# A change to a kernel

A Trainium2 kernel in raw Bass. Each change is traced through the code before it is run; then its result is given, and at the end why.

## The inputs

From the reference program:

~~~python
D_MODEL = 1024
BATCH = 1
SEQ = 512
DEPTH = 2
N_CONV_LAYERS = DEPTH // 2
N_ATTN_LAYERS = DEPTH - N_CONV_LAYERS
CONV_WIDTH = 3
HEAD_DIM = 64
N_HEADS = D_MODEL // HEAD_DIM
BRANCHES = ((128, 1), (512, 4), (2048, 16))
N_BRANCHES = len(BRANCHES)
Q_WIDTH = N_BRANCHES * N_HEADS * HEAD_DIM
D_FF = -(-8 * D_MODEL // (3 * 256)) * 256
ROPE_THETA = 10000.0
RMS_EPS = 1e-6
NEG_INF = -1e30
DEPTH_2 = 1
D_MIX = D_MODEL
N_Q_HEADS = 8
N_KV_HEADS = 2
Q_PER_KV = N_Q_HEADS // N_KV_HEADS
D_ATTN = N_Q_HEADS * HEAD_DIM
D_CONV = D_MIX - D_ATTN
CONV_WIDTH_2 = 31
WINDOW = 128
BLOCK = 128
N_BUCKETS = 32
MAX_EXACT = N_BUCKETS // 2
MAX_DISTANCE = 128
D_FF_2 = int(math.ceil(8 * D_MODEL / 3 / 256) * 256)
EPS = 1e-6
D_Q = N_Q_HEADS * HEAD_DIM
D_KV = N_KV_HEADS * HEAD_DIM
D_IN = D_Q + 2 * D_KV + 2 * D_CONV
_drawn_inputs = setup_inputs
def setup_inputs(seed=0):
    out = dict(first_inputs(seed))
    for name, value in second_inputs(seed + 1).items():
        if name != "x":
            out[name + "_2"] = value
    return out
def setup_inputs(seed=0):
    import zlib
    import numpy as np
    out = dict(_drawn_inputs(seed))
    spreads = {}
    factors = {'ffn_post_g_2': 3.055, 'conv_dw_b_2': 3.68, 'conv_ln_b_2': 7.568, 'attn_sinks_2': 8.0}
    for name, (base, spread) in spreads.items():
        noise = np.random.default_rng([zlib.crc32(name.encode()), seed]).standard_normal(out[name].shape)
        drawn = base * np.exp(spread * noise) if base else spread * noise
        out[name] = __import__('jax').numpy.asarray(drawn.astype(out[name].dtype))
    for name, factor in factors.items():
        out[name] = (out[name] * factor).astype(out[name].dtype)
    return out
~~~

## The kernel

This version passes the check below. Parts that the changes do not touch are left out, as marked.

~~~python
import itertools
import math
from contextlib import ExitStack
import numpy as np
import concourse.bass as bass
from concourse import mybir
F32 = mybir.dt.float32
F32R = mybir.dt.float32r
BF16 = mybir.dt.bfloat16
I32 = mybir.dt.int32
ACT = mybir.ActivationFunctionType
ALU = mybir.AluOpType
AX = mybir.AxisListType
P = 128
S = 512
# ... lines 16 to 19 left out
HD = 64
HALF = HD // 2
EPS = 1e-6
NEG = -1e30
# ... lines 24 to 27 left out
PE_BLOCK = CB - 1
# ... lines 29 to 64 left out
CDB = CDW + TAPS2 * CB
LNG = CDB + CB
# ... lines 67 to 70 left out
LAST_ROWS = [None, FFN_A - 1, QKV - 1, FFN_B - 1, IN2 - 1, FFN_C - 1, UNITS - 1]
PI_CLAMP = 3.1415925
TWO_PI_1, TWO_PI_2, TWO_PI_3 = 6.28125, 1.9350051879882812e-3, 3.0199159819567528e-7
class SelfOrder:
# ... lines 75 to 82 left out
    def wait(self, back=0):
        self.eng.wait_ge(self.sem, self.value(back))
    def link(self, ins):
        self.mark(ins)
        self.wait()
# ... lines 88 to 99 left out
GROUP_STEPS = [(pair, names) for pair in range(2) for names in PAIR_STEPS]
def interleaved(units, chunks):
    done = 0
    for n, (pair, names) in enumerate(GROUP_STEPS):
        for name in names:
            yield "step", pair, name
# ... lines 106 to 113 left out
def program(nc, x_t, pos, w_all, par, par2, masks, ident_c, zr_c, rel, onehot, skew, out_t):
    ctx = ExitStack()
    with ctx:
        cursor = [-(-nc.sbuf_base // 32) * 32]
        def sb(name, shape, dt=F32, at=None):
# ... lines 119 to 130 left out
        x_hi = sb("x_hi", [P, KC, S], F32R)
        x_lo = sb("x_lo", [P, KC, S], F32R)
        region = cursor[0]
        ff_hi = sb("ff_hi", [P, FC, S], F32R)
        ff_lo = sb("ff_lo", [P, FC, S], F32R)
        cursor[0] += 2048
        K16 = KC * S * 4
        y = sb("y", [P, KC, S], at=region)
        mix_hi = sb("mix_hi", [P, KC, S], F32R, at=region + K16)
        mix_lo = sb("mix_lo", [P, KC, S], F32R, at=region + 2 * K16)
        tail = region + 3 * K16
        u1 = sb("u1", [P, 2, S + 2], at=tail)
        cg = sb("cg", [P, 2, S], at=tail + 4160)
        cv = sb("cv", [P, 2, S], at=tail + 4160 + 4096)
        o_t = sb("o_t", [P, KC, S], at=region)
        qk = sb("qk", [P, 12, S], at=tail)
        qk_next = sb("qk_next", [P, 12, S], at=region + K16)
        turned = sb("turned", [P, 4, S], at=region + K16 + 12 * S * 4)
        v_at = tail + 12 * S * 4
        v1s = [sb(f"v1s{b}", [P, 4, 2, 3 * HD], at=v_at + b * 4 * 2 * 3 * HD * 4) for b in range(3)]
        p2s = [sb(f"p2s{n}", [P, 8, 256], at=region + 8192 * n) for n in range(2)]
        q2 = sb("q2", [P, 4, S], at=tail)
        k2 = sb("k2", [P, S], at=tail + 8192)
        v2 = sb("v2", [P, 4, P], at=tail + 8192 + 2048)
        u2_at = tail + 8192 + 4096
        u2 = sb("u2", [P, CB, S + 32], at=u2_at)
        c2_at = u2_at + CB * (S + 32) * 4
        c2 = sb("c2", [P, CB, S], at=c2_at)
        bias2 = sb("bias2", [P, 8, 256], at=c2_at + CB * S * 4)
        par2_s = sb("par2_s", [P, P2COLS], at=c2_at + CB * S * 4 + 8192)
        work_at = cursor[0]
        work = sb("work", [P, 6, S])
        r_pre = sb("r_pre", [P, S])
        cos_t = sb("cos_t", [P, S])
        sin_t = sb("sin_t", [P, S])
        par_s = sb("par_s", [P, PCOLS])
        mask_b = sb("mask_b", [P, 3 * P], BF16)
        ident = sb("ident", [P, P])
        ident_b = sb("ident_b", [P, P], BF16)
        zr = sb("zr", [P, P + 3])
        ones = sb("ones", [P, P])
        eps_t = sb("eps_t", [P, 1])
        r_col = sb("r_col", [P, 8])
        st = sb("st", [P, 96])
        ACC, TMP, RQ = 0, 3, 5
# ... lines 176 to 181 stand in the diff
                                      st[:, 32:40], st[:, 40:72], st[:, 72:80])
        nm2s, l2s, es2s = [[st[:, at + 8 * n:at + 8 * n + 8] for n in range(2)] for at in (0, 16, 32)]
        nsink, rl2 = st[:, 48:56], st[:, 56:64]
        ln_squares = p2s[0]
        PADDED = TAPS2 - 1 + S
        u_hi = sb("u_hi", [P, PADDED], F32R, at=region + K16 + 4 * S * 4)
        u_lo = sb("u_lo", [P, PADDED], F32R, at=region + 2 * K16 + 4 * S * 4)
        rel_s = sb("rel_s", [P, 8], at=region)
        onehot_s = sb("onehot_s", [P, 384], at=region + 64)
        erow = sb("erow", [P, 384], at=region + 2048)
        pos_i = sb("pos_i", [P, S], I32, at=region + 4096)
        ang = sb("ang", [P, S], at=region + 6144)
        turn = sb("turn", [P, S], I32, at=region + 8192)
        mask_f = sb("mask_f", [P, 3 * P], at=region + 10240)
        bank = [ctx.enter_context(nc.psum_tensor(f"bank{i}", [P, S], F32)) for i in range(8)]
        w_landed = [sem(f"w_landed{p}") for p in range(2)]
        w_rounded = sem("w_rounded")
        w_split = sem("w_split")
        unit_done = sem("unit_done")
        evac = sem("evac")
        first_landed = [sem(f"first_landed{n}") for n in range(PIECES)]
        first_rounded = sem("first_rounded")
        first_split = sem("first_split")
        par_loaded = sem("par_loaded")
        tables_loaded = sem("tables_loaded")
        par2_loaded = sem("par2_loaded")
        skew_written = sem("skew_written")
        bias_loaded = sem("bias_loaded")
        out_written = sem("out_written")
        consts_ready = sem("consts_ready")
        casts_ready = sem("casts_ready")
        y_done = sem("y_done")
        y_copied = sem("y_copied")
        ysq_done = sem("ysq_done")
        yacc_done = sem("yacc_done")
        ystat_done = sem("ystat_done")
        yr_ready = sem("yr_ready")
        h_ready = sem("h_ready")
        xhi_done = sem("xhi_done")
        x_ready = sem("x_ready")
        xsq_done = sem("xsq_done")
        xacc_done = sem("xacc_done")
        xstat_done = sem("xstat_done")
        xr_ready = sem("xr_ready")
        mixf_ready = sem("mixf_ready")
# ... lines 227 to 240 left out
        at_scores = sem("at_scores")
        at_negmax = sem("at_negmax")
        at_exp = sem("at_exp")
# ... lines 244 to 248 left out
        at_trans = sem("at_trans")
        at_ptcopy = sem("at_ptcopy")
        at_av = sem("at_av")
        at_rl = sem("at_rl")
        at_out = sem("at_out")
# ... lines 254 to 290 left out
        PRE_GAIN = [G_MIX_PRE, G_FFN_PRE, None, G_FFN_PRE + KC, G2_MIX_PRE, G2_FFN_PRE]
# ... lines 292 to 302 left out
        def pair_count(group, pair, per, n):
            return per * (2 * group + pair) + n
        V0_BANKS = (bank[2], bank[3])
        V12_BANKS = (bank[0], bank[1], bank[4], bank[5])
        def score_bank(group, it, a):
            return bank[a if group < 3 else 2 * (it % 2) + a]
# ... lines 309 to 311 left out
        def _(sp):
            sp.dma_start(par_s[:], par).then_inc(par_loaded, 16)
            for n in range(PIECES):
                part, rows = piece(n), slice(2 * n, 2 * n + 2)
                for p in range(2):
                    sp.dma_start(w_raw[p][:, part], w_all[p][:, part]).then_inc(first_landed[n], 16)
# ... lines 318 to 349 left out
        def _(act):
# ... lines 351 to 357 left out
            def round_parts(u, parts, last):
                p = u % 2
                for part, g in parts:
                    ins = nc.scalar.activation(w_hi[p][:, part], w_raw[p][:, part], ACT.Copy,
                                               scale=1.0 if g is None else g)
                if last:
# ... lines 364 to 369 left out
            def rstd(stat, out, width, ready):
                order.link(nc.scalar.activation(out, stat, ACT.Ln, bias=eps_t[:], scale=1.0 / width))
                nc.scalar.activation(out, out, ACT.Exp, scale=-0.5).then_inc(ready, 1)
# ... lines 373 to 384 left out
            def pre_norm_block(t, m):
                scale = 1.0 if PRE_GAIN[t] is None else gain(PRE_GAIN[t] + m)
                nc.scalar.activation(x_hi[:, m, :], h[:, m, :], ACT.Copy, scale=scale).then_inc(xhi_done, 1)
# ... lines 388 to 391 left out
            def pre_norm_rstd(t):
                round_unit(LAST_ROWS[t] + 3 if t else 2)
                act.wait_ge(xstat_done, t + 1)
                rstd(bank[3][:], r_pre[:], D, xr_ready)
# ... lines 396 to 400 left out
            def ffn(u0, ev, n, sil):
                def pair(l, i=None, first=False):
# ... lines 403 to 413 left out
                pair(0, first=True)
                with act.Fori(0, (FC - 2) // 4) as i:
                    pair(2, i)
                    pair(4, i)
            def down(u0):
                with act.Fori(0, 4) as i:
                    for l in range(2):
                        round_unit(u0 + l + 2, i, 2)
                for l in (8, 9):
                    if u0 + l + 2 < UNITS:
                        round_unit(u0 + l + 2)
            act.wait_ge(par_loaded, 16)
            act.wait_ge(consts_ready, 2)
            for n in range(PIECES):
                act.wait_ge(first_landed[n], 16 * 3)
                for p in range(2):
                    ins = nc.scalar.activation(w_hi[p][:, piece(n)], w_raw[p][:, piece(n)], ACT.Copy)
                    if n == PIECES - 1:
                        ins.then_inc(w_rounded, 1)
                    elif p:
                        ins.then_inc(first_rounded, 1)
                for m in (2 * n, 2 * n + 1):
                    pre_norm_block(0, m)
            pre_norm_rstd(0)
            for l in range(12):
                if l == 5:
                    for n, dst in enumerate((sin_t, cos_t)):
                        act.wait_ge(angle_ready, n + 1)
                        nc.scalar.activation(dst[:], (work[:, 4, :], work[:, 5, :])[n], ACT.Sin).then_inc(trig_done, 1)
                if l % 3 == 2:
                    for m in range(2):
                        b = 2 * (l // 3) + m
                        act.wait_ge(mixf_ready, b + 1)
                        nc.scalar.activation(mix_hi[:, b, :], cg[:, m, :], ACT.Copy).then_inc(mixhi_done, 1)
                if l:
                    round_unit(l + 2)
            for l in range(3):
                round_unit(CONV_OUT + l + 2)
            post_norm(1)
            pre_norm(1)
            ffn(FFN_A, EV_FFN_A, 0, 0)
            down(DOWN_A)
            post_norm(2)
            pre_norm(2)
            def attend(group, pair, name):
                def cnt(per, n):
# ... lines 460 to 481 stand in the diff
                elif name == "V3":
                    for a in range(2):
                        act.wait_ge(at_av, cnt(16, 15 + a))
                        l_rows = slice(HD, P) if a == 0 else slice(0, HD)
                        o_rows = slice(0, HD) if a == 0 else slice(HD, P)
                        nc.scalar.activation(ln_l[o_rows, a, :], bank[6 + a][l_rows, :], ACT.Ln).then_inc(at_rl, 1)
                        act.wait_ge(at_rl, cnt(4, 2 * a + 1))
                        nc.scalar.activation(ln_l[o_rows, a, :], ln_l[o_rows, a, :], ACT.Exp,
                                             scale=-1.0).then_inc(at_rl, 1)
            def move_qk(group):
                act.wait_ge(rope_done, 6 * group + 6)
                for half in range(2):
                    for j in range(4):
                        at = 64 * (j % 2) + 32 * half
                        act.dma_start(qk[at:at + 32, j // 2::2, :],
                                      qk_next[32 * j:32 * j + 32, half::2, :]).then_inc(qk_moved, 16)
            nc.scalar.preload_act_table_set("natural_log_exp_and_others")
            for lam in range(1, GROUP - 2):
                round_unit(QKV + lam + 2)
            move_qk(0)
            for g in range(1, 4):
                u0 = QKV + GROUP * g
                round_unit(u0)
                for kind, x, step in interleaved(6, 16):
                    if kind == "step":
                        attend(g - 1, x, step)
                    elif kind == "chunk" and step < 4:
                        round_piece(u0 + x + 1, step)
                round_unit(u0 + 7)
                move_qk(g)
                round_unit(u0 + 8)
            def mix_hi_block(b):
                act.wait_ge(at_out, 2 * b + 3)
                nc.scalar.activation(mix_hi[:, b, :], o_t[:, b, :], ACT.Copy).then_inc(mixhi_done, 1)
            act.wait_ge(qk_moved, MOVE * 4)
            for n, (pair, names) in enumerate(GROUP_STEPS):
                for name in names:
                    attend(3, pair, name)
                if 1 <= n < 7:
                    mix_hi_block(n - 1)
                elif n in (8, 11):
                    round_unit(ATT_OUT + (n == 11))
            for b in (6, 7):
                mix_hi_block(b)
# ... lines 526 to 545 left out
            def exponentials(t):
# ... lines 547 to 549 left out
                for hh in range(8):
                    nc.scalar.activation(x[:, hh, lo:256], x[:, hh, lo:256], ACT.Exp,
                                         bias=nm2s[t % 2][:, hh:hh + 1],
                                         accum_out=l2s[t % 2][:, hh:hh + 1]).then_inc(b_exp, 1)
                nc.scalar.activation(es2s[t % 2], es2s[t % 2], ACT.Exp).then_inc(b_exp, 1)
# ... lines 555 to 560 left out
            for t in range(4):
# ... lines 562 to 564 left out
                for hh in range(4, 8):
                    act.wait_ge(b_exp, 9 * t + hh + 1)
                    nc.scalar.activation(x[:, hh, lo:256], x[:, hh, lo:256], ACT.Copy,
                                         scale=rl2[:, hh:hh + 1]).then_inc(b_prob, 1)
                if t == 3:
                    act.wait_ge(ln_sum, 1)
                    nc.scalar.activation(work[:, 4, :], bank[0][:], ACT.Copy, scale=1.0 / C2).then_inc(ln_mean, 1)
# ... lines 572 to 583 left out
                elif t == 2:
                    act.wait_ge(unit_done, DIAG2 + 2)
                    nc.scalar.activation(c2[:, PE_BLOCK, :], bank[7][:], ACT.Identity,
                                         bias=par2_s[:, CDB + PE_BLOCK:CDB + PE_BLOCK + 1]).then_inc(pe_conv_taken, 1)
# ... lines 588 to 601 left out
            for b in range(CB):
                act.wait_ge(ln_scaled, b + 1)
                nc.scalar.activation(c2[:, b, :], c2[:, b, :], ACT.Silu, bias=par2_s[:, LNB + b:LNB + b + 1],
                                     scale=par2_s[:, LNG + b:LNG + b + 1]).then_inc(z_done, 1)
# ... lines 606 to 625 left out
        def _(dve):
# ... lines 627 to 636 left out
            def rest_parts(u, parts, last):
                p = u % 2
                for part, g in parts:
                    hi = w_hi[p][:, part].bitcast(F32)
                    if g is None:
                        ins = v.tensor_tensor(w_lo[p][:, part], w_raw[p][:, part], hi, ALU.subtract)
                    else:
                        ins = v.scalar_tensor_tensor(w_lo[p][:, part], w_raw[p][:, part], g, hi,
                                                     ALU.mult, ALU.subtract)
                if last:
# ... lines 647 to 656 left out
            def xadd(t, m):
# ... lines 658 to 662 left out
                v.tensor_tensor(work[:, ACC, :], work[:, ACC, :], work[:, 1 + m % 2, :], ALU.add).then_inc(xacc_done, 1)
            def post_norm(t):
                last = LAST_ROWS[t]
                for m in range(KC):
                    if m < KC - 1:
                        dve.wait_ge(y_done, 7 * (t - 1) + m + 1)
                    else:
                        dve.wait_ge(unit_done, last + 1)
                    if t != 5:
                        v.tensor_copy(y[:, m, :], bank[m][:]).then_inc(y_copied, 1)
                    elif m < 4:
                        v.tensor_copy(y[:, m, :], bank[OUT2_BANK[m]][:]).then_inc(y_copied, 1)
                    else:
                        dve.wait_ge(part_saved, m - 3)
                        v.tensor_tensor(y[:, m, :], y[:, m, :], bank[OUT2_BANK[m]][:], ALU.add).then_inc(y_copied, 1)
                    if m >= 2:
# ... lines 679 to 681 left out
                        v.tensor_tensor(work[:, ACC, :], work[:, ACC, :], work[:, 1 + (m - 1) % 2, :],
                                        ALU.add).then_inc(yacc_done, 1)
                if last + 2 < UNITS:
                    rest_unit(last + 1)
                    rest_unit(last + 2)
                dve.wait_ge(yr_ready, t)
            def residual(t, m):
# ... lines 689 to 693 left out
                v.tensor_tensor(h[:, m, :], h[:, m, :], work[:, TMP + m % 2, :], ALU.add).then_inc(h_ready, 1)
# ... lines 695 to 706 left out
            def scaled(dst, src, r=None):
                return v.tensor_tensor(dst, src, r_pre[:] if r is None else r, ALU.mult)
# ... lines 709 to 711 left out
            def ffn(u0, ev, t, sil):
                def pair(l, i=None, first=False):
# ... lines 714 to 735 left out
                pair(0, first=True)
                with dve.Fori(0, (FC - 2) // 4) as i:
                    order.enter(i, 2)
                    pair(2, i)
                    pair(4, i)
# ... lines 741 to 747 left out
            for n in range(PIECES):
                for p in range(2):
                    if n == PIECES - 1:
                        dve.wait_ge(w_rounded, p + 1)
                    elif p == 0:
# ... lines 753 to 757 left out
                    elif p:
# ... lines 759 to 766 left out
            v.tensor_copy(mask_b[:], mask_f[:]).then_inc(casts_ready, 1)
            v.tensor_copy(ident_b[:], ident[:]).then_inc(casts_ready, 1)
            dve.wait_ge(b_row, 1)
            v.tensor_copy(erow[0:8, :], bank[2][0:8, 0:384]).then_inc(b_rowcopied, 1)
            def rotary_angles():
                order.link(v.tensor_copy(work[:, 3, :], pos_i[:]))
                order.link(v.tensor_scalar(ang[:], work[:, 3, :], gain(INV_FREQ), None, ALU.mult))
                for n in range(2):
                    r = work[:, 4 + n, :]
                    order.link(v.tensor_scalar(turn[:], ang[:], 1.0 / (2 * math.pi), 0.25 * n, ALU.mult, ALU.add))
                    src = ang[:]
                    for part in (TWO_PI_1, TWO_PI_2, TWO_PI_3):
                        order.link(v.scalar_tensor_tensor(r, turn[:], -part, src, ALU.mult, ALU.add))
                        src = r
                    order.link(v.tensor_scalar(r, r, 0.5 * math.pi * n, PI_CLAMP, ALU.add, ALU.min))
                    v.tensor_scalar(r, r, -PI_CLAMP, None, ALU.max).then_inc(angle_ready, 1)
            order.link(v.memset(u1[:, :, 0:2], 0.0))
            dve.wait_ge(xr_ready, 1)
            for l in range(12):
# ... lines 786 to 790 left out
                if l % 3 == 0:
                    if l == 0:
                        order.link(v.tensor_tensor(work[:, 2, :], r_pre[:], r_pre[:], ALU.mult))
# ... lines 794 to 799 left out
                elif l % 3 == 1:
# ... lines 801 to 809 left out
                    for tap in range(TAPS1):
                        for m in range(2):
                            w = gain(CONVW + tap * KC + 2 * g3 + m)
                            src = u1[:, m, tap:tap + S]
                            if tap == 0:
                                ins = v.tensor_scalar(cv[:, m, :], src, w, None, ALU.mult)
                            else:
                                order.wait(1)
                                ins = v.scalar_tensor_tensor(cv[:, m, :], src, w, cv[:, m, :], ALU.mult, ALU.add)
# ... lines 819 to 846 left out
            transition(2)
            dve.wait_ge(xr_ready, 3)
            v.tensor_tensor(cos_t[:], cos_t[:], r_pre[:], ALU.mult)
            order.mark(v.tensor_tensor(sin_t[:], sin_t[:], r_pre[:], ALU.mult))
            dve.wait_ge(rcol_ps, 1)
            v.tensor_copy(r_col[:], bank[2][:, 0:8]).then_inc(rcol_ready, 1)
            v.memset(cm, 0.0).then_inc(at_out, 1)
            for b in range(3):
                order.mark(v.memset(v1s[b][:, :, :, HD:2 * HD], 1.0))
            order.wait()
            dve.wait_ge(rcol_ready, 1)
            def rotate_first(lam, b, group):
                f = 1.0 if lam % 2 else HD ** -0.5
                if group or lam:
                    dve.wait_ge(rope_done, 6 * group + lam)
                v.scalar_tensor_tensor(turned[:, 0, :], b[0][:], f, cos_t[:], ALU.mult, ALU.mult)
                return v.scalar_tensor_tensor(turned[:, 3, :], b[0][:], f, sin_t[:], ALU.mult, ALU.mult)
            def rotate_second(lam, b, group):
                br, is_k = lam // 2, lam % 2
                f = 1.0 if is_k else HD ** -0.5
                dst = [qk_next[:, 4 * br + 2 * is_k + n, :] for n in range(2)]
                if br:
                    dst = [d.rearrange("p (r n) -> p n r", r=4) for d in dst]
                def seen(slot):
                    t_ = turned[:, slot, :]
                    return t_.rearrange("p (n r) -> p n r", r=4) if br else t_
                v.scalar_tensor_tensor(turned[:, 1, :], b[1][:], f, sin_t[:], ALU.mult, ALU.mult)
                v.scalar_tensor_tensor(turned[:, 2, :], b[1][:], f, cos_t[:], ALU.mult, ALU.mult).then_inc(evac, 1)
                dve.wait_ge(evac, EV_QKV + EV_GROUP * group + lam + 1)
                v.tensor_tensor(dst[0], seen(0), seen(1), ALU.subtract)
                v.tensor_tensor(dst[1], seen(2), seen(3), ALU.add).then_inc(rope_done, 1)
            def take_v(br, t, src):
                src = src.rearrange("p (a c d) -> p a c d", a=2, c=2)
                col = r_col[:, (4 if br == 0 else 0) + t:(4 if br == 0 else 0) + t + 1]
                dst = v1s[br][:, t, :, :].rearrange("p a (c d) -> p a c d", c=3)[:, :, 0:3:2, :]
                return v.tensor_scalar(dst, src, col, None, ALU.mult)
            def take_v0():
                for t in range(4):
                    ins = take_v(0, t, V0_BANKS[t // 2][:, (t % 2) * 256:(t % 2) * 256 + 256])
                ins.then_inc(evac, 1)
            def take_v12():
                for t in range(4):
                    for br in (1, 2):
                        ins = take_v(br, t, V12_BANKS[t][:, (br - 1) * 256:br * 256])
                ins.then_inc(evac, 1)
# ... lines 892 to 916 stand in the diff
                    order.link(v.tensor_copy(nm0r, bank[4][:, 0:8]))
                elif name[0] == "T":
                    it = int(name[1])
                    k = ITEM_ORDER[it]
                    lo = P if it == 0 else 0
                    for a in range(2):
                        dve.wait_ge(at_trans, cnt(16, 2 * k + a + 1))
                        if k:
                            dve.wait_ge(at_av, cnt(16, 2 * (k - 1) + a + 1))
                        if it < 4:
                            c = (256 - lo) // P
                            src = bank[4 + a][:, lo:256].rearrange("p (c i r) -> p c r i", c=c, r=4)
                            dst = pt[:, a, lo:256].rearrange("p (c r i) -> p c r i", c=c, r=4)
                            if c == 1:
                                v.tensor_copy(dst[:, 0], src[:, 0]).then_inc(at_ptcopy, 1)
                            else:
                                v.tensor_copy(dst, src).then_inc(at_ptcopy, 1)
                        else:
                            v.tensor_copy(pt[:, a, :], bank[4 + a][:, 0:256]).then_inc(at_ptcopy, 1)
                elif name == "FACTOR":
                    dve.wait_ge(at_c0, cnt(1, 1))
                    for j in range(4):
                        rows = slice(32 * j, 32 * j + 32)
                        dst = cm[rows, :].rearrange("p (r j a) -> p r j a", r=4, j=4)[:, :, j, :]
                        ins = v.tensor_copy(dst, c0[rows, :].rearrange("p (r a) -> p r a", r=4))
                    ins.then_inc(at_cm, 1)
                elif name == "FACTORPERM":
                    dve.wait_ge(at_perm, cnt(2, 2))
                    order.link(v.tensor_copy(c0n, bank[5][:, 0:8]))
                    for t in range(4):
                        lo = P if t == 0 else 0
                        for a in range(2):
                            dve.wait_ge(at_exp, cnt(16, 2 * t + a + 1))
                            v.tensor_scalar(p0[:, a, t, lo:256], p0[:, a, t, lo:256],
                                            c0n[:, 2 * t + a:2 * t + a + 1], None, ALU.mult).then_inc(at_scaled, 1)
                elif name == "OUT":
                    for a in range(2):
                        dve.wait_ge(at_rl, cnt(4, 2 * a + 2))
                        rows = slice(0, HD) if a == 0 else slice(HD, P)
                        blk = 2 * group + pair
                        dst = o_t[rows, blk, :].rearrange("p (n r) -> p r n", r=4)
                        v.tensor_tensor(dst, bank[6 + a][rows, :].rearrange("p (r n) -> p r n", r=4),
                                        ln_l[rows, a, :].rearrange("p (r n) -> p r n", r=4),
                                        ALU.mult).then_inc(at_out, 1)
            for lam in range(GROUP):
# ... lines 962 to 966 left out
                elif lam == 6:
                    take_v0()
                elif lam == 8:
# ... lines 970 to 974 left out
            for g in range(1, 4):
# ... lines 976 to 980 left out
                for kind, x, step in interleaved(6, 16):
                    if kind == "step":
                        attend(g - 1, x, step)
                    elif kind == "half_end":
                        dve.wait_ge(half_done, 6 * (g - 1) + x + 1)
                        rotate_first(x, (bank[2], bank[3]), g).then_inc(half_read, 1)
                    elif kind == "unit_end":
# ... lines 988 to 991 left out
                    elif kind == "chunk" and 4 <= step < 12:
# ... lines 993 to 1003 left out
            for n, (pair, names) in enumerate(GROUP_STEPS):
                for name in names:
                    attend(3, pair, name)
                if 1 <= n < 7:
                    mix_lo_block(n - 1)
                elif n in (8, 11):
# ... lines 1010 to 1026 left out
            for pair in itertools.zip_longest(late, early[19:]):
                taps += [x for x in pair if x is not None]
            def conv_taps(n):
                for tap, b in [taps.pop(0) for _ in range(min(n, len(taps)))]:
                    w = par2_s[:, CDW + tap * CB + b:CDW + tap * CB + b + 1]
                    src = u2[:, b, tap:tap + S]
                    if tap == 0:
                        ins = v.tensor_scalar(c2[:, b, :], src, w, par2_s[:, CDB + b:CDB + b + 1], ALU.mult, ALU.add)
                    else:
                        order.wait(1)
                        ins = v.scalar_tensor_tensor(c2[:, b, :], src, w, c2[:, b, :], ALU.mult, ALU.add)
                    order.mark(ins)
            for l in range(7):
# ... lines 1040 to 1046 left out
                elif l in (1, 3):
                    scaled(work[:, 2, :], b[0][:])
                    scaled(work[:, 3, :], b[1][:]).then_inc(evac, 1)
                elif l in (4, 5):
# ... lines 1051 to 1075 left out
            def logits(t):
# ... lines 1077 to 1079 left out
                for n in range(4):
                    ins = v.scalar_tensor_tensor(x[:, 2 * n:2 * n + 2, lo:256],
                                                 bank[n][:].rearrange("p (h k) -> p h k", h=2)[:, :, lo:256],
                                                 HD ** -0.5, bias2[:, 2 * n:2 * n + 2, lo:256], ALU.mult, ALU.add)
                ins.then_inc(b_logits, 1)
                dve.wait_ge(b_logits, t + 1)
                order.link(v.tensor_reduce(nm2, x[:, :, lo:256], AX.X, ALU.max, negate=True))
                order.link(v.tensor_tensor(nm2, nm2, nsink, ALU.min))
                v.tensor_tensor(es2s[t % 2], par2_s[:, SINK:SINK + 8], nm2, ALU.add).then_inc(b_negmax, 1)
# ... lines 1089 to 1098 left out
            for t in range(4):
# ... lines 1100 to 1106 left out
                order.link(v.tensor_tensor(l2s[t % 2], l2s[t % 2], es2s[t % 2], ALU.add))
# ... lines 1108 to 1153 left out
        def _(pe):
            mm = nc.tensor.matmul
            def products(out, w, hi, lo, start, stop, flip=False, **kw):
                pairs = ((w[0], hi), (w[0], lo), (w[1], hi))
                for n, (a, b) in enumerate(pairs):
                    ins = mm(out, b if flip else a, a if flip else b,
# ... lines 1160 to 1178 left out
            def xstat(t):
                pe.wait_ge(xacc_done, 7 * (t + 1))
                mm(bank[3][:], ones[:], work[:, 0, :], start=True, stop=True).then_inc(xstat_done, 1)
            def first_units(t, u):
                early = 5
                if t:
                    for _ in range(WARM):
                        mm(bank[1][:, 0:3 * P], ident_b[:], mask_b[:], start=True, stop=True)
# ... lines 1187 to 1229 left out
            def last_rows(t, u, c, hi, lo, banks=range(KC)):
# ... lines 1231 to 1241 left out
                mm(bank[0][:], ones[:], work[:, 0, :], start=True, stop=False)
                pe.wait_ge(ysq_done, KC * t)
                mm(bank[0][:], ones[:], work[:, 2, :], start=False, stop=True).then_inc(ystat_done, 1)
# ... lines 1245 to 1259 left out
                    if c < 3:
                        rows(u0 + c, c, mix_hi, mix_lo, start=c == 0)
                    else:
                        last_rows(t, u0 + c, c, mix_hi, mix_lo)
            pe.wait_ge(consts_ready, 2)
            first_units(0, CONV_IN)
            pe.wait_ge(tables_loaded, 16 * 6)
            mm(bank[2][0:8, 0:384], rel_s[0:33, :], onehot_s[0:33, :], start=True, stop=True).then_inc(b_row, 1)
            pe.wait_ge(casts_ready, 2)
            pe.wait_ge(b_rowcopied, 1)
            for l in range(2, 12):
                unit(CONV_IN + l, l, EV_CONV)
            projection(1, CONV_OUT, EV_FFN_A, [2, 4, 6, 8])
            ffn(1, FFN_A, EV_FFN_A)
            down(2, DOWN_A, EV_QKV, 0)
            first_units(2, QKV)
            for n in range(8):
                cols = slice(n, S, 4) if n < 4 else slice((n - 4) * P, (n - 3) * P)
                ins = mm(bank[2][:, n:n + 1], r_pre[0:1, cols], ones[0:1, 0:1], start=True, stop=True)
            ins.then_inc(rcol_ps, 1)
            def v0_unit(u):
                pe.wait_ge(w_split, u + 1)
                for t in range(4):
                    cols = slice(t * P, (t + 1) * P)
                    for k in range(KC):
                        ins = products(V0_BANKS[t // 2][:, (t % 2) * 256:(t % 2) * 256 + 256], weights(u, k * 256, 256),
                                       x_hi[:, k, cols], x_lo[:, k, cols], k == 0, k == KC - 1, flip=True)
                ins.then_inc(unit_done, 1)
            def v12_unit(u, half):
                pe.wait_ge(w_split, u + 1)
                for t in range(4):
                    cols = slice(t, S, 4)
                    for n in range(KC // 2):
                        k = half * (KC // 2) + n
                        ins = products(V12_BANKS[t][:], weights(u, n * 512, 512),
                                       x_hi[:, k, cols], x_lo[:, k, cols], k == 0, k == KC - 1, flip=True)
                ins.then_inc(unit_done, 1)
            def attend(group, pair, name):
                def cnt(per, n):
                    return pair_count(group, pair, per, n)
                if name[0] == "S":
                    it = int(name[1])
                    t = it % 4
                    lo = P if it == 0 else 0
                    depth = 1 if group < 3 else 2
# ... lines 1305 to 1313 stand in the diff
                        for a in range(2):
# ... lines 1315 to 1321 stand in the diff
                    it = int(name[1])
                    k = ITEM_ORDER[it]
# ... lines 1324 to 1333 stand in the diff
                            ins = nc.tensor.transpose(bank[4 + a][:, c * P:(c + 1) * P],
                                                      src[:, c * P:(c + 1) * P], ident[:])
                        ins.then_inc(at_trans, 1)
                elif name[0] == "V":
                    it = int(name[1])
                    k = ITEM_ORDER[it]
                    t = it % 4
                    if k == 0:
                        pe.wait_ge(at_out, cnt(2, 1))
                    for a in range(2):
                        pe.wait_ge(at_ptcopy, cnt(16, 2 * k + a + 1))
                        for c in range(1 if it == 0 else 0, 2):
                            br = 0 if it < 4 else 1 + c
                            tile = t - 1 + c if it < 4 else t
                            vv = v1s[br][:, tile, pair, a * HD:a * HD + P]
                            rhs = pt[:, a, c * P:(c + 1) * P]
                            if it < 4:
                                out = bank[6 + a][:].rearrange("p (r n) -> p r n", r=4)[:, :, 32 * t:32 * t + 32]
                                rhs = rhs.rearrange("p (r i) -> p r i", r=4)
                            else:
                                out = bank[6 + a][:, t * P:(t + 1) * P]
                            ins = mm(out, vv, rhs, start=k == 0 and c == 0, stop=k == 7 and c == 1,
                                     skip_group_check=True)
                        ins.then_inc(at_av, 1)
# ... lines 1358 to 1364 stand in the diff
                                     nm0[:, 2 * j:2 * j + 2], start=True, stop=True)
                    ins.then_inc(at_perm, 1)
                elif name == "FACTORPERM":
                    pe.wait_ge(at_cm, cnt(1, 1))
                    for r in range(4):
                        ins = mm(bank[5][:, 0:8], zr[:, 3 - r:3 - r + P], cm[:, 8 * r:8 * r + 8],
                                 start=r == 0, stop=r == 3)
                    ins.then_inc(at_perm, 1)
            for lam in range(2, 6):
                if lam == 3:
                    pe.wait_ge(rcol_ready, 1)
                unit(QKV + lam, lam, EV_QKV)
            pe.wait_ge(evac, EV_QKV + 4)
            v0_unit(QKV + 6)
            pe.wait_ge(evac, EV_QKV + 5)
            v12_unit(QKV + 7, 0)
            v12_unit(QKV + 8, 1)
            for g in range(1, 4):
                u0 = QKV + GROUP * g
                pe.wait_ge(evac, EV_QKV + EV_GROUP * g)
                pe.wait_ge(qk_moved, MOVE * g)
                for kind, x, step in interleaved(6, 16):
                    if kind == "step":
                        attend(g - 1, x, step)
                    elif kind == "chunk":
                        if step == 0:
                            pe.wait_ge(w_split, u0 + x + 1)
                            if x:
                                pe.wait_ge(half_read, 6 * (g - 1) + x)
                        elif step == KC and x:
                            pe.wait_ge(evac, EV_QKV + EV_GROUP * g + x)
                        ins = block_of(u0 + x, step // KC, (bank[2], bank[3]), [step % KC])
                    elif kind == "half_end":
                        ins.then_inc(half_done, 1)
                    else:
# ... lines 1400 to 1406 stand in the diff
            pe.wait_ge(evac, EV_QKV + 4 * EV_GROUP)
            pe.wait_ge(qk_moved, MOVE * 4)
            for pair, names in GROUP_STEPS:
                for name in names:
                    attend(3, pair, name)
            pe.wait_ge(at_out, 2 * KC + 1)
            projection(3, ATT_OUT, EV_FFN_B, [10, 12, 14, 16])
            ffn(3, FFN_B, EV_FFN_B)
            down(4, DOWN_B, EV_IN2, FC)
            first_units(4, IN2)
            for l in range(2, 7):
                unit(IN2 + l, l, EV_IN2)
            pe.wait_ge(evac, EV_IN2 + 7)
            diagonals = [(n, j) for n in range(2) for j in range(PE_TAPS[n])]
            def conv_pe(count):
                for n, j in [diagonals.pop(0) for _ in range(count)]:
                    tap = PE_TAPS[0] * n + j
                    if j == 0:
                        pe.wait_ge(w_split, DIAG2 + n + 1)
                    ins = products(bank[7][:], weights(DIAG2 + n, j * P), u_hi[:, tap:tap + S], u_lo[:, tap:tap + S],
                                   tap == 0, tap == TAPS2 - 1)
                    if j == PE_TAPS[n] - 1:
                        ins.then_inc(unit_done, 1)
            def scores2(t):
                lo = P if t == 0 else 0
                if t:
                    pe.wait_ge(b_logits, t)
                for b in range(4):
                    for kv in range(2):
                        rows_ = slice(HD * kv, HD * kv + HD)
                        at = (b % 2) * 256
                        ins = mm(bank[2 * kv + b // 2][:, at + lo:at + 256], q2[rows_, b, t * P:(t + 1) * P],
                                 k2[rows_, (t - 1) * P + lo:(t + 1) * P], start=True, stop=True)
                ins.then_inc(b_scores, 1)
            scores2(0)
            for t in range(4):
                ins = nc.tensor.transpose(bank[4][:, t * P:(t + 1) * P], work[:, 0, t * P:(t + 1) * P], ident[:])
            ins.then_inc(v_turned, 1)
            pe.wait_ge(ulo_done, 1)
            conv_pe(8)
            scores2(1)
            conv_pe(8)
            pe.wait_ge(v2_ready, 1)
            for t in range(4):
                if t == 3:
# ... lines 1452 to 1455 left out
                    for b in range(CB):
                        ins = mm(bank[0][:], ones[:], c2[:, b, :], start=b == 0, stop=b == CB - 1)
                    ins.then_inc(ln_sum, 1)
                for rd in range(2):
                    if rd:
                        pe.wait_ge(b_ptcopy, 2 * t + 2)
                    elif t:
# ... lines 1463 to 1476 left out
                for hh in range(8):
# ... lines 1478 to 1480 left out
                    for c in range(1 if t == 0 else 0, 2):
                        out = bank[6][HD * (hh % 2):HD * (hh % 2) + HD, (hh // 2) * P:(hh // 2 + 1) * P]
                        at = (hh % 2) * 256 + c * P
                        ins = mm(out, v2[:, t - 1 + c, kv * HD:(kv + 1) * HD], pt2[:, hh // 2, at:at + P],
# ... lines 1485 to 1502 left out
            for b in range(CB):
                pe.wait_ge(ln_sq, b + 1)
                ins = mm(bank[1][:], ones[:], ln_squares[:, 2 * b:2 * b + 2, :].rearrange("p a n -> p (a n)"),
# ... lines 1506 to 1547 left out
def weight_units(a):
# ... lines 1549 to 1564 left out
    for hg in range(4):
        for br in range(3):
            base = br * D + 256 * hg
# ... lines 1568 to 1570 left out
        dilated = np.concatenate([q_width + br * D + 256 * hg + r256 for br in (1, 2)])
# ... lines 1572 to 1594 left out
def constants():
    q, k = np.arange(P)[:, None], np.arange(P)[None, :]
    no = np.float32(NEG)
# ... lines 1598 to 1646 left out
~~~

## The check

Each version is built for the chip and then run in the instruction-level simulator with its race detector on. The run must end, and the outputs must be finite and agree with the reference within bounds. A version can fail by a data race, a semaphore race, a deadlock, NaN or inf, wrong values, a read of memory that it has not written, or a refusal by the build. The simulator fills memory that was never written with NaN and refuses most reads of bytes that still belong to an earlier tile.

## Change 1, to the kernel above

~~~diff
--- before.py
+++ after.py
@@ -176,6 +176,9 @@
         p0 = sb("p0", [P, 2, 4, 256], at=work_at)
         pq = sb("pq", [P, 2, 256], at=4 * S * 4 + work_at)
         pt = sb("pt", [P, 2, 256], at=5 * S * 4 + work_at)
+        r_pre_p = r_pre[:].rearrange("p (a k) -> p a k", a=2)
+        def p_slot(it, a):
+            return p0[:, a, it, :] if it < 4 else pq[:, a, :] if it % 2 == 0 else r_pre_p[:, a, :]
         ln_l = sb("ln_l", [P, 2, S], at=work_at)
         pt2 = sb("pt2", [P, 4, S], at=work_at)
         nm0, nm0r, nm, c0, c0n, cm, cdiff = (st[:, 0:8], st[:, 8:16], st[:, 16:24], st[:, 24:32],
@@ -460,22 +463,12 @@
                     return pair_count(group, pair, per, n)
                 if name[0] == "S":
                     it = int(name[1])
-                    if it == 0:
-                        act.wait_ge(at_out, cnt(2, 1))
                     for a in range(2):
-                        act.wait_ge(at_scores, cnt(16, 2 * it + a + 1))
-                        lo = P if it == 0 else 0
-                        src = score_bank(group, it, a)[:, lo:256]
-                        if it < 4:
-                            act.wait_ge(at_negmax, cnt(12, 2 * it + a + 1))
-                            nc.scalar.activation(p0[:, a, it, lo:256], src, ACT.Exp,
-                                                 bias=nm0[:, 2 * it + a:2 * it + a + 1]).then_inc(at_exp, 1)
-                        else:
-                            act.wait_ge(at_negmax, cnt(12, 8 + it - 3))
-                            if it > 4:
-                                act.wait_ge(at_trans, cnt(16, 2 * (it - 5) + a + 1))
-                            n = 2 * (it - 4) + a
-                            nc.scalar.activation(pq[:, a, :], src, ACT.Exp, bias=nm[:, n:n + 1]).then_inc(at_exp, 1)
+                        act.wait_ge(at_negmax, cnt(16, 2 * it + a + 1))
+                        part = p_slot(it, a)[:, P if it == 0 else 0:256]
+                        n = 2 * (it % 4) + a
+                        nc.scalar.activation(part, part, ACT.Exp, scale=-1.0,
+                                             bias=(nm0 if it < 4 else nm)[:, n:n + 1]).then_inc(at_exp, 1)
                 elif name == "FACTOR":
                     act.wait_ge(at_diff, cnt(1, 1))
                     nc.scalar.activation(c0, cdiff, ACT.Exp).then_inc(at_c0, 1)
@@ -892,25 +885,21 @@
             def attend(group, pair, name):
                 def cnt(per, n):
                     return pair_count(group, pair, per, n)
-                if name[0] == "S" and int(name[1]) < 4:
+                if name[0] == "S":
                     it = int(name[1])
                     lo = P if it == 0 else 0
+                    m0 = lo if it < 4 else P
                     for a in range(2):
+                        n = 2 * (it % 4) + a
                         dve.wait_ge(at_scores, cnt(16, 2 * it + a + 1))
-                        v.tensor_reduce(nm0[:, 2 * it + a:2 * it + a + 1], score_bank(group, it, a)[:, lo:256],
-                                        AX.X, ALU.max, negate=True).then_inc(at_negmax, 1)
-                elif name[0] == "S":
-                    it = int(name[1])
-                    n = 2 * (it - 4)
-                    for a in range(2):
-                        dve.wait_ge(at_scores, cnt(16, 2 * it + a + 1))
-                        ins = v.tensor_reduce(nm[:, n + a:n + a + 1], score_bank(group, it, a)[:, 0:256],
-                                              AX.X, ALU.max, negate=True)
-                    order.link(ins)
-                    v.tensor_tensor(nm[:, n:n + 2], nm[:, n:n + 2], nm0r[:, n:n + 2],
-                                    ALU.min).then_inc(at_negmax, 1)
+                        if it >= 6:
+                            dve.wait_ge(at_trans, cnt(16, 2 * (it - 6) + a + 1))
+                        v.tensor_tensor_reduce(p_slot(it, a)[:, lo:256], score_bank(group, it, a)[:, lo:256],
+                                               mask_b[:, m0:m0 + 256 - lo], -1.0,
+                                               -NEG if it < 4 else nm0r[:, n:n + 1], ALU.add, ALU.min,
+                                               (nm0 if it < 4 else nm)[:, n:n + 1]).then_inc(at_negmax, 1)
                     if it == 7:
-                        dve.wait_ge(at_negmax, cnt(12, 12))
+                        dve.wait_ge(at_negmax, cnt(16, 16))
                         v.tensor_tensor(cdiff, nm, nm0r, ALU.subtract).then_inc(at_diff, 1)
                 elif name == "MAXPERM":
                     dve.wait_ge(at_perm, cnt(2, 1))
@@ -1305,9 +1294,7 @@
                     out = [score_bank(group, it, a) for a in range(2)]
                     for a in range(2):
                         if it >= depth:
-                            pe.wait_ge(at_exp, cnt(16, 2 * (it - depth) + a + 1))
-                        m0 = lo if it < 4 else P
-                        mm(out[a][:, lo:256], ident_b[:], mask_b[:, m0:m0 + 256 - lo], start=True, stop=False)
+                            pe.wait_ge(at_negmax, cnt(16, 2 * (it - depth) + a + 1))
                     parts = [(0, slice((t - 1) * P if t else 0, (t + 1) * P), slice(lo, 256))] if it < 4 else \
                         [(br, slice(t * P, (t + 1) * P), slice((br - 1) * P, br * P)) for br in (1, 2)]
                     for n, (br, keys, cols) in enumerate(parts):
@@ -1315,7 +1302,7 @@
                             rows_ = slice(HD * a, HD * a + HD)
                             last = n == len(parts) - 1
                             ins = mm(out[a][:, cols], qk[rows_, 4 * br + pair, t * P:(t + 1) * P],
-                                     qk[rows_, 4 * br + 2 + pair, keys], start=False, stop=last)
+                                     qk[rows_, 4 * br + 2 + pair, keys], start=True, stop=True)
                             if last:
                                 ins.then_inc(at_scores, 1)
                 elif name[0] == "T":
@@ -1324,10 +1311,9 @@
                     for a in range(2):
                         if it < 4:
                             pe.wait_ge(at_scaled, cnt(8, 2 * it + a + 1))
-                            src = p0[:, a, it, :]
                         else:
                             pe.wait_ge(at_exp, cnt(16, 2 * it + a + 1))
-                            src = pq[:, a, :]
+                        src = p_slot(it, a)
                         if k:
                             pe.wait_ge(at_ptcopy, cnt(16, 2 * (k - 1) + a + 1))
                         for c in range(1 if it == 0 else 0, 2):
@@ -1358,7 +1344,7 @@
                 elif name == "MAXPERM":
                     if pair == 0:
                         pe.wait_ge(evac, EV_QKV + EV_GROUP * (group + 1))
-                    pe.wait_ge(at_negmax, cnt(12, 8))
+                    pe.wait_ge(at_negmax, cnt(16, 8))
                     for r in range(4):
                         for j in range(4):
                             ins = mm(bank[4][32 * j:32 * j + 32, 2 * r:2 * r + 2], ident[:, r::4],
@@ -1400,7 +1386,7 @@
                         ins.then_inc(unit_done, 1)
                 pe.wait_ge(evac, EV_QKV + EV_GROUP * g + 6)
                 v0_unit(u0 + 6)
-                pe.wait_ge(at_exp, 32 * g)
+                pe.wait_ge(at_negmax, 32 * g)
                 pe.wait_ge(at_ptcopy, 32 * g)
                 v12_unit(u0 + 7, 0)
                 v12_unit(u0 + 8, 1)
~~~

### Trace

1. Hunks in order.
 - Allocation: `r_pre_p` views `r_pre` as [P, 2, 256]. `p_slot` sends items 0–3 to `p0`, 4 and 6 to `pq`, 5 and 7 to `r_pre_p`.
 - ACT `S`: the `at_out` wait, `at_scores` waits, PSUM read and `at_trans` wait go. Exp now runs in place on the slot with `scale=-1.0`.
 - DVE `S`: the reductions become one `tensor_tensor_reduce` that adds `mask_b`, negates, writes the slot and puts the minimum in `nm0` or `nm`. `at_negmax` goes from 12 to 16 per pair.
 - PE `S`: the mask matmul goes, scores use `start=True, stop=True`, and bank reuse waits on `at_negmax`.
 - PE `T`: the source comes from `p_slot`.
 - PE `MAXPERM`: `cnt(16, 8)`.
 - PE `v12_unit`: `at_exp, 32 * g` becomes `at_negmax, 32 * g`.

2. Arithmetic. Is the sign right? With add, scale -1 and min, the slot holds -(s + mask), and the accumulator holds the minimum of that and the initial value, which is -max. ACT then forms `exp(-1.0 * part + bias)` = exp(s + mask - max). Items 0–3 start from `-NEG` = 1e30, so the real row minimum wins. Items 4–7 start from `nm0r[:, n:n + 1]`, which replaces the old `ALU.min` with `nm0r`. A masked element stores about +1e30, and its exponential is 0. The values agree with the old form.

3. Shapes. Item 0: `lo` = 128, `m0` = 128, mask columns 128:256, slot and bank columns 128:256. Item 2: `lo` = 0, columns 0:256. Item 7: `m0` = 128, columns 128:384, inside the 384 of `mask_b`. These are the columns the deleted mask matmul used. `r_pre` has 512 columns, so two halves of 256 fit exactly.

4. Operand legality. DVE takes one tensor from PSUM (score bank), one from SBUF (`mask_b`), and a [P, 1] scalar from SBUF. The Trainium skill's PSUM page allows at most one PSUM tensor input and does not count pointer scalars, so this is legal. The output is fp32 in SBUF and all operands start at partition 0. The positional order fits out, inputs, scale, initial value, two operations, accumulator; the builder's signature is not printed, so a small doubt about it remains.

5. `at_negmax` counts. Per pair S0 gives 1, 2; S3 ends at 8; S4 gives 9, 10; S7 ends at 16. ACT waits for `2 * it + a + 1`, `MAXPERM` for 8, `cdiff` for 16, and `v12_unit` for 32 per group of two pairs. Each printed use of the old 12 has been changed. One engine increments the semaphore, one instruction per count.

6. PSUM bits. Items 4–7 write columns 0:128 and 128:256 of one bank with a start on each. Does the second start harm the first? It clears bits over the bank but not data, and neither half accumulates afterwards. Each output is finished by one matmul with K = 64, so the first half stays valid. `at_scores` sits on the last branch for each `a`; TensorE matmuls complete in order, so both halves are covered.

7. Score bank reuse. DVE is now the only reader. In groups 0–2, `depth` = 1: PE S5 waits for both negmax counts of S4 before its first matmul. In group 3, S2 waits on S0 with two bank pairs. For S0 of the next pair there is no depth wait, but T7 already waited on `at_exp` of item 7, which follows its `at_negmax`. For `v12_unit`, count 32·g covers every score read, and `at_ptcopy` covers banks 4 and 5. No collision shows.

8. Slot reuse inside a pair. S6 writes `pq` after `at_trans, cnt(16, 2 * (6 - 6) + a + 1)`, that is k = 0; S7 waits for k = 1. Are these items 4 and 5? `ITEM_ORDER` is left out. The old ACT line made S5 wait on k = 0 before overwriting item 4's `pq`, and S6 on k = 1 before overwriting item 5's, so the passing code needs that mapping. PE transposes read those slots before `at_trans`, which closes it.

9. Can the new DVE wait deadlock? `PAIR_STEPS` is left out, but the old chain bounds it. With depth 1, PE S6 waited for exp of S5, which waited for T4, so T4 precedes S6 on PE; likewise T5 precedes S7. T5 needs `at_ptcopy` from DVE T4, and DVE walks the same list. If k order is list order, T4 precedes S7 on DVE too. T4 itself needs only exp of S4, which needs DVE S4. Every dependency of the `S` and `T` entries points to an earlier entry or goes PE, DVE, ACT within one step. No cycle is found.

10. Who else needs `r_pre`? Before group 0, DVE folds it into `cos_t` and `sin_t`, and PE reads it into bank 2 for `r_col`. DVE waits `rcol_ps` before the attention steps, so the PE read is over. The later rotations use `cos_t`, `sin_t`, and `take_v` uses `r_col`; neither reads `r_pre`. Its next printed writer is `pre_norm_rstd(3)`, reached after PE passed `at_out, 2 * KC + 1` and the projection; that `rstd` rewrites all of it. Across pairs, DVE's T7 waited for item 7's transpose before the next S5. The borrowed space is free.

11. First write of `p0`. `work` slots 0–3 served `transition(2)`. DVE passed `xr_ready, 3`, which follows the PE reduction over `work[:, 0, :]`, so the earlier PE read is complete before S0. Every column ACT exponentiates was just written by DVE; T0 uses only c = 1, so columns 0:128 of item 0 are never read.

12. The removed `act.wait_ge(at_out, cnt(2, 1))`. `ln_l` overlaps the a = 0 half of `p0`. Can S0 of the next pair overwrite `ln_l` while `OUT` still reads it? The writer is now DVE, and `OUT` is an earlier DVE instruction. `at_scores` alone does not prove `at_out`, so this rests on one engine's order. The Trainium skill calls the Vector queue strict FIFO, and its DRAIN passage says the next op starts once the pipe empties, except one not held; its measured same-engine staleness is read-after-write. Here an earlier read meets a later write, and the elapsed PSUM score wait lies between. ACT's exp follows through `at_negmax`. A strict detector could object; the hazard itself does not materialise.

13. The opposite direction: ACT writes `ln_l` after `at_av, cnt(16, 15 + a)`, the last item. All transposes of `p0` precede that, so no slot is alive.

14. Small statistics. `nm0` for the next pair is overwritten after DVE itself waited for all eight `at_exp` counts in `FACTORPERM`. `nm` is overwritten after `at_trans` of item 7, behind its exp. `nm0r` is linked in `MAXPERM` before S4 reads it. `cdiff` waits for count 16. All close.

15. Weighing. The arithmetic, counts, bank reuse and slot lifetimes agree. The riskiest new access is the DVE write of `p0` over `ln_l`, closed by DVE order after `OUT`; next is the loan of `r_pre`, closed by `rcol_ps` and by `cos_t`/`sin_t` carrying the factor. The residual doubt is a detector that wants a semaphore there, or the builder's view of the new instruction. The forecast is a pass.

Verdict before the run: it passes the check (chance of passing: 76 in 100).

### Result

The version failed with a data race.

~~~text
RaceCondition: Single-core race (core 0)
WRITE(p0_95) without proper synchronization with prior op READ(ln_l_98) which is DVE instruction #1248, but this WRITE is only synchronized with DVE instructions through #1247.
Prior Instruction I-3973 : DVE TensorTensor wait:S[at_rl]>=26 out=[dt.float32@o_t_66_set+3072:[[4096, 64], [1, 4], [4, 128]]] in=[dt.float32@bank6_set:[[512, 64], [1, 512]], dt.float32@ln_l_98_set:[[1024, 64], [1, 512]]] op=AluOpType.mult  update:S[at_out]++1
Current Instruction I-3977 : DVE TENSOR_TENSOR_REDUCE_ADD_MIN wait:S[at_scores]>=113 out=[dt.float32@p0_95_set+128:[[2048, 128], [1, 128]], dt.float32@st_94_set:[[96, 128], [1, 1]]] in=[dt.float32@bank0_set+128:[[512, 128], [1, 128]], dt.bfloat16@mask_b_87_set+128:[[384, 128], [1, 128]], 1000000000000000000000000000000, -1] isa_opcode=174 verify=True op_name=TENSOR_TENSOR_REDUCE_ADD_MIN rd1_en=True subdim=0 shape=CustomDveShape.TTSS imm2=0.0 row=1 perf_max=0 stateful=False 
~~~

## Trying a fix

Step 12 names this access. The prior `OUT` (`at_rl` 26 = 4·6+2) reads `ln_l` for a = 0; the S0 write of `p0` (`at_scores` 113 = 16·7+1) follows unsynchronised. DVE must itself wait for both `at_out` increments; the change removed ACT's wait when DVE became the first writer.

~~~diff
--- before.py
+++ after.py
@@ -890,4 +890,6 @@
                     lo = P if it == 0 else 0
                     m0 = lo if it < 4 else P
+                    if it == 0:
+                        dve.wait_ge(at_out, cnt(2, 1))
                     for a in range(2):
                         n = 2 * (it % 4) + a
~~~

`cnt(2, 1)` is 15 for the reported pair: one increment from the `cm` memset and 14 from seven pairs. It covers both `OUT` reads before any `p0` write, and ACT inherits the order through `at_negmax`. All those increments come from earlier DVE instructions, so no cycle arises. The first pair needs 1, already issued. A later race or a wrong value after this point could still be hidden, but the printed counts show none. Chance of passing: 88 in 100.

The patched version passed the check.

The pass confirms that this wait removes the reported race and that no later fault was hidden behind it; the patched version was not run on a chip. The patch adds the missing order: count 15 orders both `OUT` reads of `ln_l` before the first `S0` write. The words "DVE must itself wait" above are too strict: PE's `S0` could wait on `at_out` instead, passing the order on through `at_scores`.

## Why change 1 failed

The deciding rule comes from the message: for this detector, program order on DVE does not order an earlier read before a later write; a wait or an explicit drain must. Before the change ACT wrote `p0` behind its own `act.wait_ge(at_out, cnt(2, 1))`. `at_scores` could not stand in for it, since within a pair PE waits for `at_out` only at `V` with `k == 0`, after `S0`.

On a chip (not run) only the checker likely objects. By the Trainium skill's Vector page, an instruction whose output starts in another quadrant than the last is held until every earlier Vector instruction finishes. `OUT` a = 1 writes from row 64 after row 0, so it waits for I-3973, and `S0` queues behind it. The page calls this a model.

The trace in hindsight. Step 12 found the exact pair and then closed it: "this rests on one engine's order". It granted that "A strict detector could object" but gave that too little weight. The printed kernel pointed to such a detector: `rotate_first` has `dve.wait_ge(rope_done, 6 * group + lam)`, a count that DVE itself increments, before it rewrites slots of `turned` that DVE read earlier, which is the same read-then-write shape.

Two supports in that step are also weak. "The elapsed PSUM score wait" orders nothing, since the count may arrive before `OUT` has finished. The DRAIN sentence was given with its limit, "except one not held", but the step never showed that a held instruction stands between the read and the write. Step 15 then ranked this access as "closed by DVE order after `OUT`", which repeats the error. The counts in steps 5 and 8 hold on recount.

To carry over. When a change moves a buffer's writer to another engine and deletes the old writer's wait, check that the new writer is ordered by a semaphore (for readers on its own engine, an explicit drain also serves) after every earlier reader of the overlapping bytes. This race detector asks for that order even when reader and writer share the DVE queue.
